# A change to a kernel

A Trainium2 kernel in raw Bass. Each change is traced through the code before it is run; then its result is given, and at the end why.

## The inputs

From the reference program:

~~~python
D_MODEL = 1024
BATCH = 1
SEQ = 512
DEPTH = 2
CHUNK = 64
Q_BLOCK = 128
HEAD_DIM = 64
N_HEADS_TOTAL = D_MODEL // HEAD_DIM
N_HEADS_B = N_HEADS_TOTAL // 4
N_HEADS_A = (N_HEADS_TOTAL - N_HEADS_B) // 2
N_HEADS_C = N_HEADS_TOTAL - N_HEADS_A - N_HEADS_B
DIFF_QK_DIM = HEAD_DIM // 2
DIFF_V_DIM = HEAD_DIM
WIDTH_A = N_HEADS_A * HEAD_DIM
WIDTH_B = N_HEADS_B * DIFF_V_DIM
WIDTH_C = N_HEADS_C * HEAD_DIM
B_QK_WIDTH = N_HEADS_B * 2 * DIFF_QK_DIM
D_MIX = WIDTH_A + WIDTH_B + WIDTH_C
IN_COLS = 3 * WIDTH_A + 2 * B_QK_WIDTH + WIDTH_B + 3 * WIDTH_C
LEFT_CHUNKS = 8
BAND = (LEFT_CHUNKS + 1) * CHUNK
REL_CLIP = 128
D_FF = 2816
NORM_EPS = 1e-6
NEG_INF = -1e30
FFN_RESIDUAL_WEIGHT = 0.5
N_META = 16
GROUP_HEAD_DIM = 64
D_MIX_2 = D_MODEL
ATTN_HEADS = 8
ATTN_HEAD_DIM = 64
D_ATTN = ATTN_HEADS * ATTN_HEAD_DIM
D_CONV = D_MIX_2 // 4
D_SC = D_MIX_2 - D_ATTN - D_CONV
CONV_KERNEL = 31
SC_KERNEL = 3
FFN_KERNEL = 3
RMS_EPS = 1e-6
LN_EPS = 1e-5
D_IN = sum(IN_SPLITS)
def setup_inputs(seed=0):
    out = dict(first_inputs(seed))
    for name, value in second_inputs(seed + 1).items():
        if name != "x":
            out[name + "_2"] = value
    return out
def setup_inputs(seed=0):
    import zlib
    import numpy as np
    out = dict(_drawn_inputs(seed))
    spreads = {}
    factors = {'diff_lambda_q1': 2.984,
     'diff_lambda_k1': 7.104,
     'a_dw_b_2': 4.28,
     'a_ln_g_2': 2.871,
     'a_ln_b_2': 8.0}
    for name, (base, spread) in spreads.items():
        noise = np.random.default_rng([zlib.crc32(name.encode()), seed]).standard_normal(out[name].shape)
        drawn = base * np.exp(spread * noise) if base else spread * noise
        out[name] = __import__('jax').numpy.asarray(drawn.astype(out[name].dtype))
    for name, factor in factors.items():
        out[name] = (out[name] * factor).astype(out[name].dtype)
    return out
~~~

## The kernel

This version passes the check below. Parts that the changes do not touch are left out, as marked.

~~~python
import math
from contextlib import ExitStack
import concourse.bass as bass
from concourse import mybir
F32 = mybir.dt.float32
F32R = mybir.dt.float32r
ALU = mybir.AluOpType
ACT = mybir.ActivationFunctionType
AX = mybir.AxisListType
P = 128
D = 1024
KD = D // P
FF = 2816
KF = FF // P
SEQ = 512
META = 16
LEAD = 4
LAYERS = 2
PAIR = 2 * P
# ... lines 20 to 31 left out
KINDS = "AAABBCCC"
# ... lines 33 to 37 left out
UNITS1 = 32
# ... lines 39 to 60 left out
QB = 5
# ... lines 62 to 103 left out
def schedule1():
    n = UNITS1
    steps = [Step() for s in range(n + LAG1 + 1)]
    for s, st in enumerate(steps):
        st.pv = []
# ... lines 109 to 114 left out
        if s > LAG1:
            st.pv = [s - LAG1 - 1]
            if st.pv[0] % 4 == 3:
                st.pairs = [st.pv[0] // 4]
# ... lines 119 to 126 left out
    for st in steps:
        st.parts = [st.tiles[0:2], st.tiles[2:4], st.tiles[4:]]
        st.done_in = [[g for g, t in part if t == 7] for part in st.parts]
        st.done = [g for part in st.done_in for g in part]
# ... lines 131 to 134 left out
    for st in steps:
# ... lines 136 to 143 left out
TEV1 = t_events1(STEPS1)
# ... lines 145 to 159 left out
def schedule2():
    steps = [Step() for s in range(UNITS2 + 3)]
    items = [("h", g, hf, t) for g in range(8, PW2) for hf in range(2) for t in range(8)]
    for s, st in enumerate(steps):
        st.sc = s if s < UNITS2 else None
        st.tr = s - 2 if 2 <= s < UNITS2 + 2 else None
        st.pv = s - 3 if s >= 3 else None
        st.vt = s // QB if s % QB == 1 and s < UNITS2 else None
        st.sums = SUMS_STEP.get(s, (None, None, None))
# ... lines 169 to 171 left out
        st.parts = [tiles[:a], tiles[a:c], tiles[c:]]
        st.pw = False
# ... lines 174 to 181 left out
    for st in steps:
        parts = [i for part in st.parts for i in part]
        st.halves = [(i[1], i[2]) for i in parts if i[0] == "h" and i[3] == 7]
        st.done = [g for g, hf in st.halves if hf == 1] + ([PW2] if ("w", 1, 1) in parts else [])
# ... lines 186 to 188 left out
    for st in steps:
# ... lines 190 to 197 left out
    return sum(k is not None for st in STEPS2[:step] for k in st.sums)
# ... lines 199 to 230 left out
def program(nc, I, out):
    with ExitStack() as ctx:
# ... lines 233 to 236 left out
        TM = SEQ + META
# ... lines 238 to 248 left out
        SS = sb("S", [P, 6, TM + META])
        S = [SS[:, i, :] for i in range(6)]
        r = sb("r", [P, TM])
        par = sb("par", [P, PAR_COLS])
        ident = sb("ident", [P, P])
# ... lines 254 to 267 left out
        tbias_dram = nc.dram_tensor("tbias_scratch", (LAYERS * 6, P, SEQ), F32).ap()
        rev_dram = nc.dram_tensor("rev_scratch", (LAYERS * 6, 640), F32).ap()
        ps = ctx.enter_context(nc.psum_tensor("ps", [P, 8, 512], F32))
# ... lines 271 to 285 left out
        m1 = Record()
        m1.ohi = ab("m1_ohi", [P, KD, SEQ], F32R)
        m1.olo = ab("m1_olo", [P, KD, SEQ], F32R)
        m1.q = [ab(f"m1_q{i}", [P, SEQ]) for i in range(2)]
        m1.k = [ab(f"m1_k{i}", [P, SEQ]) for i in range(2)]
        m1.vt = [ab(f"m1_vt{i}", [P, SEQ]) for i in range(2)]
        m1.v = [ab(f"m1_v{i}", [P, 4, P]) for i in range(2)]
        m1.w = [ab(f"m1_w{i}", [P, 4, SEQ]) for i in range(3)]
        m1.scan = ab("m1_scan", [P, 2, SEQ + 1])
        m1.pt = [ab(f"m1_pt{i}", [P, 2, 4, P]) for i in range(2)]
        m1.slope = ab("m1_slope", [P, 4, P], F32R)
        m1.nmax = [ab(f"m1_nmax{i}", [P, 4]) for i in range(3)]
        m1.sums = [ab(f"m1_sums{i}", [P, 4]) for i in range(3)]
        m1.inv = [ab(f"m1_inv{i}", [P, 4]) for i in range(3)]
        m1.c1 = [ab(f"m1_c1{i}", [P, 2]) for i in range(3)]
        m1.nlam = ab("m1_nlam", [P, 1])
        tb = y[:, :, :].rearrange("p k t -> p (k t)")[:, 0:6 * SEQ].rearrange("p (h c) -> p h c", h=6)
        m1.ob, m1.sqb, m1.rb = tb[:, 0:2, :], tb[:, 2:4, :], tb[:, 4:6, :]
# ... lines 304 to 323 left out
        m2.pt = [ab(f"m2_pt{i}", [P, 2, 4, P]) for i in range(2)]
# ... lines 325 to 375 left out
        def semaphores(b):
# ... lines 377 to 389 left out
            s.scores_free = sem(f"{b}_scores_free")
# ... lines 391 to 468 left out
        s_rev, s_revd, s_tbias, s_mask = sem("s_rev"), sem("s_revd"), sem("s_tbias"), sem("s_mask")
# ... lines 470 to 474 left out
        CR = 2
# ... lines 476 to 493 left out
        def gain(col, l, c):
            return par[:, bass.ds(l * KD + (col + c), 1)]
        def load_raw(sp, b, g, slot, src, shape):
# ... lines 497 to 499 left out
            sp.dma_start(dst, src.rearrange("(k p) c -> p k c", p=P)).then_inc(b.s.weights_landed[slot], 16)
        def split_hi(act, b, g, g2, slot, n=1024, into=None):
# ... lines 502 to 505 left out
            act.activation(into[:, 0:n], raw[slot][:, 0:n], ACT.Copy).then_inc(b.s.weights_hi, 1)
# ... lines 507 to 515 left out
        def tile_mm(pe, b, bank, slot, wcol, hi, lo, first, last):
            wh, wl = (whi[slot], wlo[slot]) if isinstance(slot, int) else slot
            wh, wl = wh[:, wcol:wcol + P], wl[:, wcol:wcol + P]
            for n, (t0, w) in enumerate(halves(b)):
                o = ps[:, bank + n, 0:w]
                pe.matmul(o, wh, hi[:, t0:t0 + w], start=first, stop=False)
# ... lines 522 to 556 left out
        def part_mm(pe, o, wh, wl, hi, lo, first, last):
            pe.matmul(o, wh, hi, start=first, stop=False)
# ... lines 559 to 580 left out
        def pe_first(pe, b, g, gb, tiles):
            def view(bank, h, apart=False):
                t0, w = IN[g][h]
                return ps[:, bank, t0:t0 + w] if b.nh == 1 and not apart else ps[:, bank + h, 0:w]
# ... lines 585 to 624 left out
        def act_norm(act, idx, bank, dst, bias=None):
            act.wait_ge(e.norm_sums, idx)
            src, log = (ps[:, bank, 0:dst.shape[1]], dst) if isinstance(bank, int) else (
                bank, dst.rearrange("p (a t) -> p a t", a=2))
            act.activation(log, src, ACT.Ln, bias=eps[:, :] if bias is None else bias,
# ... lines 630 to 636 left out
        def act_pre_norm(act, g, h):
            t0, w = IN[g][h]
            act_norm(act, pre(g, h), sum_bank(g, f"pre {h}") if KIND[g][1] == "1" else spare(g, h), r[:, t0:t0 + w])
            if KIND[g] == "F1":
                act.activation(ye[:, t0:t0 + w], ps[:, sum_bank(g, f"pre {h}"), 0:w], ACT.Copy,
                               bias=EPS * EPS * D / P, scale=EPS / P).then_inc(e.eps_made, 1)
        def act_x_hi(act, g, col, h, p):
# ... lines 644 to 646 left out
            for c in (2 * p, 2 * p + 1):
                ins = act.activation(xhi[:, c, t0:t0 + w], x[:, c, c0:c0 + w], ACT.Copy, scale=gain(col, LAYER[g], c))
# ... lines 649 to 672 left out
        def pool_y(pool, b, g):
            def add(dst, src):
                pool.tensor_tensor(dst, dst, src, ALU.add).then_inc(e.y_summed, 1)
# ... lines 676 to 696 left out
        def act_yevac(act, b, g, m, post_col):
# ... lines 698 to 704 left out
            for o in range(2):
                c = 2 * m + o
                ins = act.activation(tview(b, y[:, c, OFF[g]:OFF[g] + b.T]), pview(b, obank(g, m, o)), ACT.Copy,
                                     scale=gain(post_col, LAYER[g], c))
            ins.then_inc(e.out_free, 1)
        def act_ypart(act, b, g, gb, nq, m, h, post_col):
# ... lines 711 to 720 left out
            b0, step = obank(g, m, 0) + h, obank(g, m, 1) - obank(g, m, 0)
            for o in range(2):
                ins = act.activation(sq[o][:, t0:t0 + w], ps[:, b0 + o * step, 0:w], ACT.Square)
            ins.then_inc(e.y_squared, 1)
            for o in range(2):
                c = 2 * m + o
                ins = act.activation(y[:, c, y0:y0 + w], ps[:, b0 + o * step, 0:w], ACT.Copy,
# ... lines 728 to 771 left out
            sp.dma_start(xin[:, 0:2, :], tokens[:, 0:2, :]).then_inc(s_ld[1], 16)
            load_raw(sp, b, f.gb(0), 0, up_rows(0, 0), (4, PAIR))
            load_raw(sp, b, f.gb(0) + 1, 1, up_rows(0, 1), (4, PAIR))
            sp.dma_start(raw2[:, :].rearrange("p (k c) -> p k c", k=4),
                         up_rows(0, 2).rearrange("(k p) c -> p k c", p=P)).then_inc(s_raw2, 16)
            sp_params(sp)
            sp.dma_start(relin[:, :], I["rel_bias"].rearrange("l h r -> (l h) r")).then_inc(s_ld[3], 16)
            for i, n_ in enumerate(["diff_lambda_q1", "diff_lambda_k1", "diff_lambda_q2", "diff_lambda_k2"]):
                sp.dma_start(lam_in[:, i, :, :].rearrange("p l d -> p (l d)"),
                             I[n_].rearrange("l d -> (l d)").partition_broadcast(P)).then_inc(s_ld[4], 16)
            load_raw(sp, b, f.gb(0) + 3, 1, up_rows(0, 3), (4, PAIR))
            with nc.allow_non_contiguous_dma(reason="sixteen forget biases"):
                sp.dma_start(bf[:, :], I["b_forget_2"].rearrange("l h -> h l")).then_inc(s_ld[5], 16)
        def sp_ffn(sp, b, l, f, first=False):
            def up_rows(i, q):
                W = f.gate if q < 2 else f.up
                return W[bass.ds(l * D + (q % 2) * 512, 512), bass.ds(i * PAIR + f.upoff * (q // 2), PAIR)]
            if first:
                sp_first(sp, b, f, up_rows)
                for q in range(4):
                    load_raw(sp, b, f.gb(l) + 4 + q, q % 2, up_rows(1, q), (4, PAIR))
                sp.wait_ge(s_rev, 2)
                sp.dma_start(rev_dram, rev[:, :]).then_inc(s_revd, 16)
            with sp.Fori(2 if first else 0, UP_ITERS) as i:
                for q in range(4):
# ... lines 797 to 809 stand in the diff
            first = q % 2 == 0
            if first:
                pe.wait_ge(b.s.hidden_free, f.ev(l) + 2 * i + q // 2 + 1)
            apart = isinstance(i, int) and i == 0 and not b.conv
            for o in range(2):
                if o == 1 and between is not None:
                    between()
                for kk in range(4):
                    k = 4 * (q % 2) + kk
                    bank, wcol = 4 * (q // 2) + 2 * o, kk * PAIR + o * P
                    if apart:
                        for h, (t0, w) in enumerate(IN[0]):
                            ins = part_mm(pe, ps[:, bank + h, 0:w], whi[q % 2][:, wcol:wcol + P],
                                          wlo[q % 2][:, wcol:wcol + P], xhi[:, k, t0:t0 + w], xlo[:, k, t0:t0 + w],
                                          False, kk == 3)
                        continue
                    ins = tile_mm(pe, b, bank, q % 2, wcol,
                                  xhi[:, k, :], xlo[:, k, :], first and kk == 0, not first and kk == 3)
            ins.then_inc(b.s.granules_done, 1)
        def pe_strassen(pe, b, l, f, i, q, count):
            n = f.hb(l) // KF
            pe.wait_ge(b.s.weights_split, f.gb(l) + 4 * i + q + 1 + CR)
            pe.wait_ge(b.s.sums_split, STRASSEN_GRAN * n + count)
            pe.wait_ge(b.s.t_lo, 4 * n + 4)
# ... lines 834 to 836 left out
            b0, s2 = 4 * (q // 2), q % 2
# ... lines 838 to 847 left out
            for a in range(2):
                kp = 2 * (q % 2) + a
                for bank, h, first, last, wt, mv in (
# ... lines 851 to 857 left out
                    ins = part_mm(pe, ps[:, b0 + bank, h * hw:h * hw + hw], *wt, *mv,
                                  s2 == 0 and a == 0 and first, s2 == 1 and a == 1 and last)
# ... lines 860 to 938 left out
        def act_ffn(act, b, g, f):
# ... lines 940 to 943 left out
            def first_tap(i, up):
                for o in range(2):
                    act.wait_ge(b.s.up_in, 2 * f.hb(l) + 4 * i + 2 * up + o + 1)
                    act.activation(S[2 + 2 * up + o][:, 0:b.T], S[o][:, 2:2 + b.T], ACT.Copy,
                                   scale=tap(l, 2, 2 * i + o, up)).then_inc(b.s.last_tap, 1)
            n = f.hb(l) // KF
            def sums_hi(count, q):
                act.wait_ge(b.s.sums_made, STRASSEN_GRAN * n + count)
                act.activation(sumhi[q % 2][:, :], wsum[:, :], ACT.Copy).then_inc(b.s.sums_hi, 1)
            def hidden_hi(k):
                act.wait_ge(b.s.hidden_done, f.hb(l) + k + 1)
                act.activation(hhi[:, k, 0:b.T], hf[:, k, 0:b.T], ACT.Copy,
                               scale=-1.0 if k >= 2 * FIRST and k % 2 == 0 else 1.0).then_inc(b.s.hidden_hi, 1)
            def blocks_hi(i, q, count):
                act.wait_ge(b.s.weights_landed[q % 2], 16 * (f.gb2(l) + 2 * i + q // 2) + 16)
                act.wait_ge(b.s.granules_done, gb + 4 * i + q + 1)
                act.activation(blocks(whi[q % 2]), blocks(raw[q % 2]), ACT.Copy).then_inc(b.s.weights_hi, 1)
                sums_hi(count, q)
            def corner(i):
                act.wait_ge(b.s.granules_done, gb + 4 * i + 4 + CR)
                act.wait_ge(b.s.hidden_free, f.ev(l) + 2 * i + 1 + CR)
                act.activation(S[0][:, SEQ // 2:SEQ], ps[:, 4, 0:SEQ // 2], ACT.Copy).then_inc(b.s.corner_out, 1)
            def x_scaled():
                for c in range(KD):
                    ins = act.activation(xg[:, c, :], x[:, c, OFF[g]:OFF[g] + SEQ], ACT.Copy,
                                         scale=gain(PRE[KIND_AT[g]], l, c))
                ins.then_inc(b.s.x_scaled, 1)
            def t_hi(*cs):
                for c in cs:
                    j = T_ORDER[c]
                    act.wait_ge(b.s.t_made, 4 * n + c + 1)
                    act.activation(thi[:, j, :, :], tsum[:, j, :, :], ACT.Copy).then_inc(b.s.t_hi, 1)
# ... lines 976 to 981 left out
            def hidden(i):
# ... lines 983 to 985 left out
                for o in range(2):
                    act.wait_ge(b.s.hidden_done, f.hb(l) + 2 * i + o + 1)
                    act.activation(hhi[:, bass.ds(2 * i + o, 1), 0:b.T].rearrange("p a t -> p (a t)"),
                                   S[4 + o][:, 0:b.T], ACT.Copy).then_inc(b.s.hidden_hi, 1)
# ... lines 990 to 1039 left out
        def out_hi(act, b, g, gb, gb2, qs, j):
# ... lines 1041 to 1051 left out
            elif m == late and q == 0:
                act.wait_ge(b.s.pv_done, (LAYER[g] + 1) * (UNITS1 if b.n == 1 else UNITS2))
            split_hi(act, b, gb + j, gb2 + j // 2, j % 2, n, into)
        def act_out(act, b, g, gb, gb2, qs, first=2):
# ... lines 1056 to 1065 left out
            for j in range(nq * late):
                if j == nq:
                    act.preload_act_table_set("natural_log_exp_and_others")
                if first <= j + 2 < nq * late + 2 * (KIND[g][0] == "F"):
# ... lines 1070 to 1125 left out
        def dve_ffn(dve, b, g, f, ch):
# ... lines 1127 to 1148 left out
            def combine(count):
                hw = SEQ // 2
                b0, d = 4, 4
                def both(bank):
                    return ps[:, b0 + bank, :].rearrange("p (a t) -> p a t", a=2)
# ... lines 1154 to 1165 left out
                ch(dve.tensor_tensor(S[d][:, hw:SEQ], ps[:, b0 + 2, hw:SEQ], u[:, 0, :], ALU.add))
# ... lines 1167 to 1234 left out
            def hidden(i):
                dve.wait_ge(b.s.silu_done, f.hb(l) + 2 * i + 2)
                dve.tensor_tensor(hf[:, bass.ds(2 * i, 2), 0:SEQ], SS[:, 4:6, 0:SEQ], SS[:, 2:4, 0:SEQ],
# ... lines 1238 to 1252 left out
            def own_lo(i):
                for o in range(2):
                    dve.wait_ge(b.s.hidden_hi, f.hb(l) + 2 * i + o + 1)
                    h = bass.ds(2 * i + o, 1)
# ... lines 1257 to 1336 left out
        def dve_out(dve, b, g, gb, qs, ch, first=2):
            nq = len(qs)
            for j in range(first, DOWN_PAIRS * nq):
# ... lines 1340 to 1352 left out
        def act_first(act):
# ... lines 1354 to 1363 left out
            act.activation(whi[2][:, :], raw2[:, :], ACT.Copy).then_inc(b1.s.weights_hi, 1)
# ... lines 1365 to 1367 left out
                for p in range(4):
                    act_x_square(act, 0, h, p)
        def tap(l, k, chunk, up):
            return par[:, bass.ds(l * 132 + chunk + (PAR_FCW + 44 * k + 22 * up), 1)]
        def ffn1(which):
            g0 = 0 if which == 0 else FFN_GRAN + MIX1_GRAN
            return Ffn(
                gb=lambda l: l * b1.GL + g0,
                gb2=lambda l: l * (b1.GL // 2) + g0 // 2,
                ev=lambda l: l * b1.evf_layer + 2 * UP_ITERS * which, hb=lambda l: l * 2 * KF + KF * which,
                gate=I[f"ffn{which + 1}_w_gate"].rearrange("l d f -> (l d) f"),
                up=I[f"ffn{which + 1}_w_up"].rearrange("l d f -> (l d) f"), upoff=0,
                down=I[f"ffn{which + 1}_w_down"].rearrange("l f d -> (l f) d"))
        f1, f2 = ffn1(0), ffn1(1)
        mgb = lambda l: l * b1.GL + FFN_GRAN
        mgb2 = lambda l: l * (b1.GL // 2) + FFN_GRAN // 2
        win1 = I["w_in"].rearrange("l d f -> (l d) f")
        wout1 = I["w_out"].rearrange("l d f -> (l d) f")
        def sp_mix1(sp, l):
            b = b1
            for p in range(8):
                for j in range(3):
                    g = 3 * p + j
                    src = win1[bass.ds(l * D, D), QKV1[p][j]:QKV1[p][j] + P]
# ... lines 1392 to 1398 stand in the diff
                                         s_tb[h // 2], 16)
            sp_wout(sp, b, l, mgb(l) + 24, wout1)
        def sp_wout(sp, b, l, gb, W):
            for m in range(DOWN_PAIRS):
                for q in range(2):
                    src = W[bass.ds(l * D + q * 512, 512), m * PAIR:(m + 1) * PAIR]
                    load_raw(sp, b, gb + 2 * m + q, q, src, (4, PAIR))
        def gbank1(g):
            return g if g < 4 else g % 2
        def sbank(u, h, m):
            return 4 + 2 * h + m if KINDS[u // 4] == "B" else 4 + 2 * (u % 2) + h
# ... lines 1410 to 1415 stand in the diff
            U = l * UNITS1
            TE = l * len(TEV1)
            def gtile(g, t):
                if t == 0:
                    pe.wait_ge(s.weights_split, mgb(l) + g + 1 + CR)
                    if g > 3:
                        pe.wait_ge(s.columns_out, l * 24 + g + 1)
                ins = tile_mm(pe, b, gbank1(g), g % 2, t * P, xhi[:, t, :], xlo[:, t, :], t == 0, t == 7)
                if t == 7:
                    ins.then_inc(s.granules_done, 1)
            def otile(g, t):
                q = g - 24
                o, kk = (t // 4, t % 4) if q == 0 else (t % 2, t // 2)
                if t == 0:
                    pe.wait_ge(s.weights_split, mgb(l) + g + 1 + CR)
                if q == 0 and kk == 0:
                    pe.wait_ge(s.columns_out, l * 24 + 23 + o + CR)
                k = 4 * q + kk
                if o == 0 or q == 0:
                    pe.wait_ge(s.o_hi_out, l * 8 + k + 2)
                    pe.wait_ge(s.o_lo_out, l * 8 + k + 2)
                    if KINDS[k] == "B":
                        pe.wait_ge(s.b_lo, l + 1)
                ins = tile_mm(pe, b, obank(sub, 0, o), g % 2, kk * PAIR + o * P, m1.ohi[:, k, :], m1.olo[:, k, :],
                              k == 0, k == 7)
                if t == 7:
                    ins.then_inc(s.granules_done, 1)
            def fill(tiles):
                for g, t in tiles:
                    (gtile if g < 24 else otile)(g, t)
            def scores(u):
# ... lines 1447 to 1452 stand in the diff
                    for m in range(maps):
                        a = 64 * h + rows * m
                        ins = pe.matmul(ps[:, sbank(u, h, m), 0:n], m1.q[p % 2][a:a + rows, P * j:P * j + P],
                                        m1.k[p % 2][a:a + rows, 0:n], start=True, stop=(maps == 1))
                if kind == "B":
                    pe.wait_ge(s.slopes, l + 1)
                    for h in range(2):
                        for m in range(2):
                            ins = pe.matmul(ps[:, sbank(u, h, m), 0:n], m1.slope[:, 2 * (p - 3) + h, :],
                                            distr[:, SEQ - n:SEQ], start=False, stop=True)
                ins.then_inc(s.scores_done, 1)
            def vtrans(p):
                e = TEV1["v", p]
                pe.wait_ge(s.columns_out, l * 24 + 3 * p + 3 + CR)
                pe.wait_ge(s.transposed_out, TE + e + 1)
                for t in range(4):
                    ins = pe.transpose(ps[:, 2, P * t:P * t + P], m1.vt[p % 2][:, P * t:P * t + P], ident[:, :])
                ins.then_inc(s.transposed, 1)
            def ptrans(u, h):
# ... lines 1472 to 1480 stand in the diff
                pe.wait_ge(s.transposed_out, TE + TEV1["p", u, 1] + 2)
                if u == 0:
                    pe.wait_ge(s.columns_out, l * 24 + 4 + CR)
                if j == 0:
                    pe.wait_ge(s.o_hi_out, l * 8 + p + 1)
                    pe.wait_ge(s.o_lo_out, l * 8 + p + 1)
                for t in range(j + 1):
                    for h in range(2):
                        ins = pe.matmul(ps[64 * h:64 * h + 64, 3, P * j:P * j + P],
                                        m1.v[p % 2][:, t, 64 * h:64 * h + 64], m1.pt[u % 2][:, h, t, :],
                                        start=(t == 0), stop=(t == j))
                ins.then_inc(s.pv_done, 1)
            def norm_sums(c):
                pe.wait_ge(s.b_act_steps, l * 2 + 1)
                pe.wait_ge(s.transposed_out, TE + TEV1["x", c] + 1)
                ins = pe.matmul(ps[:, 2, :], bd[:, :], m1.sqb[:, c, :], start=True, stop=True)
                ins.then_inc(s.transposed, 1)
            if l == 0:
                pe_constants(pe)
            pe_first(pe, b, sub, mgb(l), [[(gbank1(g), t * P, t, t == 0, t == 7) for t in range(8)] for g in range(3)])
# ... lines 1501 to 1506 stand in the diff
                    fill(st.tiles[4:])
                if st.sc is not None:
# ... lines 1509 to 1518 stand in the diff
                    norm_sums(0)
                if st.vt is not None:
                    vtrans(st.vt)
                if st.sc != 0:
                    fill(st.parts[2])
                if st.extra is not None:
                    norm_sums(1)
            for t in range(4, 8):
                otile(25, t)
            pe_out(pe, b, sub, mgb(l) + 24, OUT_Q, m1.ohi, m1.olo, begun=1)
        def act_mix1(act, l):
            b, s = b1, b1.s
            sub = l * 3 + 1
            U = l * UNITS1
            TE = l * len(TEV1)
            def hi_split(g):
                split_hi(act, b, mgb(l) + g, mgb2(l) + g // 2, g % 2)
            hi_split(3)
            split_hi(act, b, mgb(l) + 4, mgb2(l) + 2, 0, into=whi[0])
            act_pre_norm(act, sub, 0)
            act_pre_norm(act, sub, 1)
            def outputs(p_):
                act.wait_ge(s.pv_done, U + 4 * p_ + 4)
                if KINDS[p_] == "B":
                    act.activation(m1.ob[:, p_ - 3, :], ps[:, 3, :], ACT.Copy).then_inc(s.o_hi_out, 1)
                    if p_ == 4:
                        act.wait_ge(s.o_hi_out, l * 8 + p_ + 2)
                        act.activation(m1.sqb[:, :, :], m1.ob[:, :, :], ACT.Square).then_inc(s.b_act_steps, 1)
                else:
                    act.activation(m1.ohi[:, p_, :], ps[:, 3, :], ACT.Copy).then_inc(s.o_hi_out, 1)
            def transposed(v, h):
                nn = unit1(v)[3]
# ... lines 1551 to 1558 stand in the diff
                    act.wait_ge(s.max_done, l * MAX1 + u + 1)
                    for i in range(2):
                        w = m1.w[u % 3][:, i, 0:n]
                        ins = act.activation(w, w, ACT.Exp, bias=m1.nmax[u % 3][:, i:i + 1],
                                             accum_out=m1.sums[u % 3][:, i:i + 1])
                    ins.then_inc(s.exp_done, 1)
                    return
                act.wait_ge(s.transposed, TE + TEV1["p", u - 3, 1] + 1)
                for h in range(2):
                    act.wait_ge(s.max_done, l * MAX1 + 12 + 2 * (u - 12) + h + 1)
                    for m in range(2):
                        ins = act.activation(m1.w[u % 3][:, 2 * m + h, 0:n], ps[:, sbank(u, h, m), 0:n], ACT.Exp,
                                             bias=m1.nmax[u % 3][:, 2 * h + m:2 * h + m + 1],
                                             accum_out=m1.sums[u % 3][:, 2 * m + h:2 * m + h + 1])
                ins.then_inc(s.exp_done, 1)
                act.wait_ge(s.exp_done, U + u + 1)
                act.sem_inc(s.scores_free, 1)
            def sigmoids(u):
                p, j, kind, n = unit1(u)
                w = m1.w[u % 3]
                act.wait_ge(s.scores_done, U + u + 1)
                act.wait_ge(s.transposed, TE + TEV1["p", u - 3, 1] + 1)
                S_ = ps[:, sbank(u, 0, 0):sbank(u, 0, 0) + 2, 0:n]
                act.activation(w[:, 0:2, 0:n], S_, ACT.Sigmoid)
                act.activation(w[:, 2:4, 0:n], S_, ACT.Sigmoid, scale=-1.0).then_inc(s.exp_done, 1)
                act.wait_ge(s.exp_done, U + u + 1)
                act.sem_inc(s.scores_free, 1)
            for h in range(4):
                ins = act.activation(m1.slope[:, h, :], ident[:, :], ACT.Copy, scale=-SLOPE[h])
            ins.then_inc(s.slopes, 1)
# ... lines 1589 to 1601 stand in the diff
                    outputs(p_)
                for g in st.done_in[1]:
                    if g < 24:
                        hi_split(g + 2)
                if st.vt is not None:
                    act.wait_ge(s.transposed, TE + TEV1["v", st.vt] + 1)
                    act.activation(m1.v[st.vt % 2][:, :, :].rearrange("p a b -> p (a b)"), ps[:, 2, :],
                                   ACT.Copy).then_inc(s.transposed_out, 1)
                for g in st.done_in[2]:
                    if g < 24:
                        hi_split(g + 2)
                if st.extra is not None:
                    for c in range(2):
                        act.wait_ge(s.transposed, TE + TEV1["x", c] + 1)
                        act.activation(m1.rb[:, c, :], ps[:, 2, :], ACT.Ln, bias=eps[:, :],
                                       scale=1.0 / 64).then_inc(s.transposed_out, 1)
                    act.wait_ge(s.transposed_out, TE + TEV1["x", 1] + 2)
                    act.activation(m1.rb[:, :, :], m1.rb[:, :, :], ACT.Exp, scale=-0.5).then_inc(s.b_act_steps, 1)
                if n_step == B_NORM + 2:
                    act.wait_ge(s.b_scaled, l + 1)
                    for c in range(2):
                        ins = act.activation(m1.ohi[:, 3 + c, :], m1.ob[:, c, :], ACT.Copy,
                                             scale=par[:, bass.ds(l + PAR_SUBLN, 1)])
                    ins.then_inc(s.b_hi, 1)
            act_out(act, b, sub, mgb(l) + 24, mgb2(l) + 12, OUT_Q)
        def dve_mix1(dve, l, ch):
            b, s = b1, b1.s
            sub = l * 3 + 1
            U = l * UNITS1
            TE = l * len(TEV1)
            def evac(g):
# ... lines 1633 to 1635 left out
                factor = (B_SCALE if KINDS[p] == "B" else 0.125) if j == 0 else 1.0
# ... lines 1637 to 1643 left out
            ch(dve.tensor_copy(m1.nlam[:, 0:1], nlam[:, bass.ds(l, 1)]))
            def weights(u):
                p, j, kind, n = unit1(u)
                w, inv, c1 = m1.w[u % 3], m1.inv[u % 3], m1.c1[u % 3]
                dve.wait_ge(s.exp_done, U + u + 1)
# ... lines 1649 to 1654 left out
            def probabilities(u):
# ... lines 1656 to 1658 left out
                if kind != "B":
                    dve.wait_ge(s.exp_done, U + u + 1)
# ... lines 1661 to 1666 left out
                elif kind == "B":
# ... lines 1668 to 1685 left out
            def logits(u):
# ... lines 1687 to 1693 left out
                dve.wait_ge(s.scores_done, U + u + 1)
                if kind == "A":
                    if u >= 3:
                        dve.wait_ge(s.transposed, TE + TEV1["p", u - 3, 1] + 1)
                    b0 = sbank(u, 0, 0)
                    ch(dve.tensor_tensor(w[:, 0:2, 0:n], ps[:, b0:b0 + 2, 0:n], tb[:, 2 * p:2 * p + 2, SEQ - n:SEQ],
                                         ALU.add))
                    ch.wait()
                    dve.sem_inc(s.scores_free, 1)
                    dve.tensor_reduce(nmax[:, 0:2], w[:, 0:2, 0:n], AX.X, ALU.max, negate=True).then_inc(s.max_done, 1)
                else:
                    for h in range(2):
                        b0 = sbank(u, h, 0)
                        dve.tensor_reduce(nmax[:, 2 * h:2 * h + 2], ps[:, b0:b0 + 2, 0:n], AX.X, ALU.max,
                                          negate=True).then_inc(s.max_done, 1)
            def outputs(p_):
                dve.wait_ge(s.o_hi_out, l * 8 + p_ + 2)
                if KINDS[p_] == "B":
# ... lines 1712 to 1715 left out
            for n_step, st in enumerate(STEPS1):
                last = n_step - 1 if 0 < n_step <= UNITS1 else None
                if last is not None:
                    if KINDS[last // 4] == "B":
# ... lines 1720 to 1722 left out
                if st.sc is not None and KINDS[st.sc // 4] != "C":
                    logits(st.sc)
                if last is not None and KINDS[last // 4] == "B":
# ... lines 1726 to 1738 left out
                if n_step == B_NORM + 4:
                    dve.wait_ge(s.b_scaled, l + 1)
                    dve.wait_ge(s.b_hi, l + 1)
                    dve.scalar_tensor_tensor(out=m1.olo[:, 3:5, :], in0=m1.ob[:, :, :],
                                             scalar=par[:, bass.ds(l + PAR_SUBLN, 1)],
# ... lines 1744 to 1761 left out
        def sp_mix2(sp, l):
            for g in range(OUT2):
                if g == PW2:
                    load_raw(sp, b2, g2b(l) + g, g % 2, pw2[bass.ds(l * 2 * P, 2 * P), :], (2, PAIR))
# ... lines 1766 to 1768 left out
                load_raw(sp, b2, g2b(l) + g, g % 2, win2[bass.ds(row, D), c0:c0 + P], (8, P))
            for m in range(DOWN_PAIRS):
                for j, q in enumerate(OUT2_ORDER):
                    src = wout2[bass.ds(l * D + q * 512, 512), m * PAIR:(m + 1) * PAIR]
                    load_raw(sp, b2, g2b(l) + OUT2 + 2 * m + j, j, src, (4, PAIR))
# ... lines 1774 to 1789 left out
        def pe_mix2(pe, l):
            b, s = b2, b2.s
            sub = 3 * LAYERS + 2 * l
            U = l * UNITS2
            TE = l * len(TEV2)
# ... lines 1795 to 1831 left out
            def omm(m, o, k, first, last):
                j = OUT2_ORDER.index(k // 4)
                wcol = (k % 4) * PAIR + o * P
                return tile_mm(pe, b, obank(sub, m, o), j if m == 0 else home(sub, m, j), wcol, m2.ohi[:, k, :],
                               m2.olo[:, k, :], first, last)
            def otile(o, k):
# ... lines 1838 to 1842 left out
                elif k == 0:
                    pe.wait_ge(s.exp_done, U + UNITS2)
                return omm(0, o, k, k == 0, k == 3)
            def scores(u):
# ... lines 1847 to 1850 left out
                else:
                    pe.wait_ge(s.exp_done, U + u)
# ... lines 1853 to 1871 left out
            def vtrans(p, n_step):
                e = TEV2["v", p]
                pe.wait_ge(s.columns_out, l * NCOL + QKV2[p] + 3 + CR)
                pe.wait_ge(s.transposed_out, TE + e + 1)
                pe.wait_ge(s.sums_read, XE + sums_before(n_step) + 1)
                pe.transpose(ps[0:2 * META, 7, 0:P], m2.vt16[p % 2][:, :], ident[:, :])
                for t in range(4):
                    t0 = META + P * t
                    ins = pe.transpose(ps[:, 2, P * t:P * t + P], m2.vt[p % 2][:, t0:t0 + P], ident[:, :])
# ... lines 1881 to 1883 left out
            def ptrans(u, h, n_step):
                p, qb, t0, nq, n = unit2(u)
                if h == 0:
                    pe.wait_ge(s.probs_done, U + u + 1)
                pe.wait_ge(s.transposed_out, TE + TEV2["p", u, h] + 1)
                if h == 0:
                    bank, c0 = tail_bank(qb)
                    if bank == 6:
                        pe.wait_ge(s.sums_read, XE + sums_before(n_step) + 1)
                    ins = pe.transpose(ps[0:2 * META, bank, c0:c0 + P], m2.wf[u % 3][:, 0:2 * META], ident[:, :])
                for t in range(qb):
                    ins = pe.transpose(ps[:, 2, P * t:P * t + P],
                                       m2.w[u % 3][:, h, META + P * t:META + P * t + P], ident[:, :])
                ins.then_inc(s.transposed, 1)
            def pv(u):
                p, qb, t0, nq, n = unit2(u)
                pe.wait_ge(s.transposed_out, TE + TEV2["p", u, 1 if qb else 0] + 2)
                if qb == 0:
                    pe.wait_ge(s.transposed_out, TE + TEV2["v", p] + 2)
                if qb < 2:
                    pe.wait_ge(s.o_hi_out, l * 8 + 2 * p + qb + 1)
                c0 = P * max(qb - 1, 0)
                ins = pe.matmul(ps[:, 3, c0:c0 + nq], m2.v16[p % 2][:, :], m2.pt16[u % 2][:, 0:nq],
                                start=True, stop=(qb == 0))
                for t in range(qb):
                    for h in range(2):
                        ins = pe.matmul(ps[64 * h:64 * h + 64, 3, c0:c0 + nq], m2.v[p % 2][:, t, 64 * h:64 * h + 64],
                                        m2.pt[u % 2][:, h, t, :], start=False, stop=(t == qb - 1))
                ins.then_inc(s.pv_done, 1)
            def sums(k, n_step):
# ... lines 1914 to 1923 left out
                if n_step >= UNITS2:
                    pe.wait_ge(s.exp_done, U + UNITS2)
                if n_step > UNITS2:
                    pe.wait_ge(s.transposed_out, TE + TEV2["p", UNITS2 - 1, 0] + 2)
                for bank, (t0, w) in zip((SUMS_BANK, SUMS_BANK + 1), halves(b)):
                    for j, src in enumerate(srcs):
                        ins = pe.matmul(ps[:, bank, 0:w], mat[:, 0:P], src[:, t0:t0 + w],
# ... lines 1931 to 1941 left out
            for n_step, st in enumerate(STEPS2):
                if st.tr is not None:
                    ptrans(st.tr, 0, n_step)
# ... lines 1945 to 1947 left out
                if st.pv is not None:
                    pv(st.pv)
                if st.sums[0] is not None:
                    sums(st.sums[0], n_step)
                if st.tr is not None and unit2(st.tr)[1] > 0:
                    ptrans(st.tr, 1, n_step)
# ... lines 1954 to 1966 left out
            pe.wait_ge(s.transposed_out, TE + len(TEV2) + 1)
# ... lines 1968 to 1982 left out
        def act_mix2(act, l):
            b, s = b2, b2.s
            sub = 3 * LAYERS + 2 * l
            U = l * UNITS2
            TE = l * len(TEV2)
# ... lines 1988 to 2001 left out
            for g in range(2, 8):
                if g > 2:
                    hi_split(g + 2)
                if g == 3:
                    act.wait_ge(s.forget_sums, l + 1)
                    for a in (0, 64):
                        ins = act.activation(m2.nfx[a:a + 8, :], m2.nf, ACT.Copy)
# ... lines 2009 to 2013 left out
            def transposed(v, h):
                p, qb, t0, nq, n = unit2(v)
                act.wait_ge(s.transposed, TE + TEV2["p", v, h] + 1)
                if h == 0 and v >= 2:
                    act.wait_ge(s.pv_done, U + v - 1)
                if h == 0:
                    src = ps[0:2 * META, 6, 0:P] if qb == QB - 1 else ps[0:2 * META, 2, 3 * P:4 * P]
                    ins = act.activation(m2.pt16[v % 2][:, :], src, ACT.Copy)
                if qb:
                    ins = act.activation(m2.pt[v % 2][:, h, 0:qb, :].rearrange("p a b -> p (a b)"),
                                         ps[:, 2, 0:P * qb], ACT.Copy)
                ins.then_inc(s.transposed_out, 1)
            def norm(u):
                n = unit2(u)[4]
                act.wait_ge(s.inv_done, U + u + 1)
                for h in range(2):
                    w = m2.w[u % 3][:, h, 0:n]
                    ins = act.activation(w, w, ACT.Copy, scale=m2.inv[u % 3][:, h:h + 1])
                ins.then_inc(s.probs_done, 1)
            def exps(u):
                n = unit2(u)[4]
                act.wait_ge(s.max_done, U + u + 1)
                if u >= 3:
                    v = u - 3
                    act.wait_ge(s.transposed, TE + TEV2["p", v, 1 if unit2(v)[1] else 0] + 1)
# ... lines 2039 to 2043 left out
            def outputs(v):
                p, qb, t0, nq, n = unit2(v)
                if qb in (0, QB - 1):
                    act.wait_ge(s.pv_done, U + v + 1)
                    dst, src = (y[:, p, 0:META], ps[:, 3, 0:META]) if qb == 0 else (y[:, p, META:TM], ps[:, 3, :])
                    act.activation(dst, src, ACT.Copy).then_inc(s.o_hi_out, 1)
            def square(c):
                t = head_tile(c)
                if c == 3:
                    act.wait_ge(s.head_scaled, l * 8 + 2)
                    act.wait_ge(s.pv_done, U + UNITS2)
# ... lines 2055 to 2077 left out
            def hi(c):
                act.wait_ge(s.head_scaled, l * 8 + HEADS_ORDER.index(c) + 1)
                act.activation(m2.ohi[:, c, :], y[:, c, :], ACT.Copy,
                               scale=gain(PAR_HEADG, l, c)).then_inc(s.head_hi, 1)
            def pw_out(o):
                act.wait_ge(s.granules_done if o else s.pw_done, g2b(l) + PW2 + 1 + CR if o else l + 1)
                act.activation(tview(b, y[:, 4 + o, :]), pview(b, 0), ACT.Copy).then_inc(s.pw_out, 1)
            for n_step, st in enumerate(STEPS2):
# ... lines 2086 to 2110 left out
                if st.vt is not None:
                    act.wait_ge(s.transposed, TE + TEV2["v", st.vt] + 1)
                    act.activation(m2.v16[st.vt % 2][:, :], ps[0:2 * META, 7, 0:P], ACT.Copy)
                    act.activation(m2.v[st.vt % 2][:, :, :].rearrange("p a b -> p (a b)"), ps[:, 2, :],
                                   ACT.Copy).then_inc(s.transposed_out, 1)
                if st.pv is not None:
                    if st.pv == UNITS2 - 1:
                        square(3)
                    outputs(st.pv)
# ... lines 2120 to 2126 left out
                if n_step == LN_STEP + 3:
                    act.wait_ge(s.ln_scaled, l + 1)
                    for c in range(2):
                        ins = act.activation(aconv[:, c, :], aconv[:, c, :], ACT.Silu,
                                             bias=par[:, bass.ds(l * 2 + (PAR_LNB + c), 1)],
                                             scale=par[:, bass.ds(l * 2 + (PAR_LNG + c), 1)])
                    ins.then_inc(s.ln_silu, 1)
                    act.wait_ge(s.ln_silu, 2 * l + 1)
                    act.activation(m2.ahi[:, :, :], aconv[:, :, :], ACT.Copy).then_inc(s.ln_silu, 1)
# ... lines 2136 to 2142 left out
        def dve_mix2(dve, l, ch):
            b, s = b2, b2.s
            sub = 3 * LAYERS + 2 * l
            U = l * UNITS2
            TE = l * len(TEV2)
# ... lines 2148 to 2165 left out
            def evac(g):
                dve.wait_ge(s.granules_done, g2b(l) + g + 1 + CR)
                rows = 8 if g == 0 else P
                src = ps[0:rows, gbank(g):gbank(g) + 2, 0:b.w]
# ... lines 2170 to 2173 left out
                if g in QKV2:
                    ins = dve.scalar_tensor_tensor(out=dst, in0=src, scalar=0.125, in1=rr, op0=ALU.mult, op1=ALU.mult)
                else:
                    ins = dve.tensor_tensor(dst, src, rr, ALU.mult)
# ... lines 2178 to 2195 left out
            def short_conv(c, part):
# ... lines 2197 to 2199 left out
                for k in ((2,), (1,), (0,))[part]:
                    w = par[:, bass.ds(l * 6 + (PAR_SCW + 2 * k + c), 1)]
# ... lines 2202 to 2211 left out
            def depthwise(n):
                for t, c in DW_OPS[dw_at[0]:dw_at[0] + n]:
                    w = par[:, bass.ds(l * 2 * TAPS + (PAR_DW + 2 * t + c), 1)]
                    src, dst = apad[:, c, t:t + TM], aconv[:, c, :]
                    if t == 0:
                        dve.tensor_scalar(dst, src, w, par[:, bass.ds(l * 2 + (PAR_DWB + c), 1)], ALU.mult,
                                          ALU.add).then_inc(s.dw_taps, 1)
                    else:
                        dve.wait_ge(s.dw_taps, l * len(DW_OPS) + 2 * (t - 1) + c + 1)
                        dve.scalar_tensor_tensor(out=dst, in0=src, scalar=w, in1=dst, op0=ALU.mult,
# ... lines 2222 to 2233 left out
            dve.tensor_scalar(m2.u, m2.u, bf[:, bass.ds(l, 1)], None, ALU.add).then_inc(s.forget_in, 1)
# ... lines 2235 to 2259 left out
            def largest(u):
                n = unit2(u)[4]
                dve.wait_ge(s.scores_done, U + u + 1)
# ... lines 2263 to 2273 left out
            for n_step, st in enumerate(STEPS2):
                if 0 < n_step <= UNITS2:
                    u = n_step - 1
                    dve.wait_ge(s.exp_done, U + u + 1)
# ... lines 2278 to 2373 left out
        def pool_masks(pool):
            pool.memset(ident[:, :], 0.0).then_inc(s_mask, 1)
            pool.wait_ge(s_mask, 1)
            pool.affine_select(out=ident[:, :], in_=ident[:, :], compare_op=ALU.not_equal, fill=1.0, base=0,
# ... lines 2378 to 2391 left out
        def dve_setup(dve, ch):
# ... lines 2393 to 2396 left out
            for b in (b1, b2):
                dve.sem_inc(b.s.hidden_free, CR)
                dve.sem_inc(b.s.columns_out, CR)
                dve.sem_inc(b.s.scores_free, CR)
# ... lines 2401 to 2462 left out
        def act_constants(act):
            act.wait_ge(s_const, 1)
            act.activation(identr[:, :], ident[:, :], ACT.Copy).then_inc(s_round, 1)
            for i in range(4):
                a = 32 * i
                act.activation(sel[a:a + 32, :], ident[a:a + 32, a:a + 8], ACT.Copy).then_inc(s_round, 1)
# ... lines 2469 to 2471 left out
            act.activation(negr[:, :], negc[:, :], ACT.Copy).then_inc(s_round, 1)
            act.activation(distr[:, :], dist[:, :], ACT.Copy).then_inc(s_round, 1)
        def pe_setup(pe):
# ... lines 2475 to 2477 left out
            for h, ld in enumerate((s_ld[1], s_ld[6])):
                if h == 1:
                    pe.wait_ge(s_ld[0], 16 * 6)
                    pe.transpose(ps[:, 7, 0:PSIZE[0]], prow[0][0:PSIZE[0], :],
                                 ident[0:PSIZE[0], 0:PSIZE[0]]).then_inc(s_pt, 1)
                pe.wait_ge(ld, 16)
                for c in range(KD):
                    if h == 1 and c == 6:
                        pe.wait_ge(s_pc, 1)
                    for a in range(2):
                        t0 = P * (2 * (c % 2) + a)
                        ins = pe.transpose(ps[:, 4 * h + c // 2, t0:t0 + P], xin[:, 2 * h + a, P * c:P * c + P],
                                           ident[:, :])
                    if c % 2:
                        ins.then_inc(s_xt, 1)
        def pe_params(pe):
            pe.wait_ge(s_ld[2], 16 * NLD_PAR)
            pe.wait_ge(e.x_new, 2)
            for c in range(KD):
                ins = pe.transpose(ps[:, 1, META * c:META * c + META], metain[:, P * c:P * c + P],
                                   ident[0:META, 0:META])
            ins.then_inc(s_xt, 1)
            pe.wait_ge(e.x_new, 4)
            for i in range(1, 6):
                n_ = PSIZE[i]
                c0 = PCOL[i] - PSIZE[0]
                pe.transpose(ps[:, 3, c0:c0 + n_], prow[i][0:n_, :], ident[0:n_, 0:n_]).then_inc(s_pt, 1)
# ... lines 2505 to 2510 left out
        def _(sp):
            for l in range(LAYERS):
                sp_ffn(sp, b1, l, f1, first=(l == 0))
# ... lines 2514 to 2540 left out
        def _(act):
# ... lines 2542 to 2550 left out
            for a in range(4):
                for h in range(2 if a < 2 else 1):
                    act.wait_ge(s_ot, 2 * a + h + 1)
                    act.activation(xout[:, a, 512 * h:512 * h + 512], ps[:, 2 * a + h, :], ACT.Copy).then_inc(s_oh, 1)
# ... lines 2555 to 2569 left out
        def _(pe):
# ... lines 2571 to 2580 left out
            for a in range(4):
                for h in range(2):
                    for c in range(4):
# ... lines 2584 to 2587 left out
                        ins = pe.transpose(ps[:, 2 * a + h, P * c:P * c + P], x[:, 4 * h + c, t0:t0 + P], ident[:, :])
# ... lines 2589 to 2610 left out
~~~

## The check

Each version is built for the chip and then run in the instruction-level simulator with its race detector on. The run must end, and the outputs must be finite and agree with the reference within bounds. A version can fail by a data race, a semaphore race, a deadlock, NaN or inf, wrong values, a read of memory that it has not written, or a refusal by the build. The simulator fills memory that was never written with NaN and refuses most reads of bytes that still belong to an earlier tile.

## Change 1, to the kernel above

~~~diff
--- before.py
+++ after.py
@@ -797,13 +797,14 @@
                     load_raw(sp, b, f.gb(l) + 4 * i + q, q % 2, up_rows(i, q), (4, PAIR))
             if first:
                 sp.wait_ge(s_revd, 16)
-                b0 = rev_dram[0:1, P - 1:P]
-                src = bass.AP(tensor=b0.tensor, offset=b0.offset, ap=[[640, 12], [-1, P], [1, SEQ]])
-                sp.dma_start(tbias_dram, src).then_inc(s_tbias, 16)
             for m in range(DOWN_PAIRS):
                 for q, k in enumerate(DOWN_Q):
                     src = f.down[bass.ds(l * FF + q * 512, k * P), m * PAIR:(m + 1) * PAIR]
                     load_raw(sp, b, f.gb(l) + UP_GRAN + 6 * m + q, q % 2, src, (k, PAIR))
+                    if first and m == 1:
+                        b0 = rev_dram[2 * q:2 * q + 1, P - 1:P]
+                        src = bass.AP(tensor=b0.tensor, offset=b0.offset, ap=[[640, 2], [-1, P], [1, SEQ]])
+                        sp.dma_start(tbias_dram[2 * q:2 * q + 2, :, :], src).then_inc(s_tbias, 16)
         def pe_up_granule(pe, b, l, f, i, q, between=None):
             g = f.gb(l) + 4 * i + q
             pe.wait_ge(b.s.weights_split, g + 1 + CR)
@@ -1392,7 +1393,7 @@
                     load_raw(sp, b, mgb(l) + g, g % 2, src, (8, P))
                 if p == 1:
                     sp.wait_ge(e.norm_sums, pre(3 * l + 1, 1))
-                    sp.wait_ge(s_tbias, 16)
+                    sp.wait_ge(s_tbias, 6 * 16)
                     for h in (0, 2, 4):
                         sp.dma_start(tb[:, h:h + 2, :],
                                      tbias_dram[l * 6 + h:l * 6 + h + 2, :, :].rearrange("h p c -> p h c")).then_inc(
@@ -1410,6 +1411,10 @@
         def unit1(u):
             p, j = divmod(u, 4)
             return p, j, KINDS[p], P * (j + 1)
+        def apart(u):
+            return all(KINDS[v // 4] != "B" for v in (u + 1, u + 2) if v < UNITS1)
+        def tbank(u, h):
+            return 4 + 2 * ((u + 1) % 2) if h == 1 and apart(u) else 2
         def pe_mix1(pe, l):
             b, s = b1, b1.s
             sub = l * 3 + 1
@@ -1447,6 +1452,8 @@
                 p, j, kind, n = unit1(u)
                 pe.wait_ge(s.columns_out, l * 24 + 3 * p + 2 + CR)
                 pe.wait_ge(s.scores_free, U + u + (2 if "B" in KINDS[p] + KINDS[max(u - 1, 0) // 4] else 1))
+                if u >= 3 and apart(u - 3):
+                    pe.wait_ge(s.transposed_out, TE + TEV1["p", u - 3, 1] + 2)
                 maps = 2 if kind == "B" else 1
                 rows = 64 // maps
                 for h in range(2):
@@ -1472,9 +1479,13 @@
                 p, j, kind, n = unit1(u)
                 if h == 0:
                     pe.wait_ge(s.probs_done, U + u + 1)
-                pe.wait_ge(s.transposed_out, TE + TEV1["p", u, h] + 1)
+                if h == 1 and apart(u):
+                    pe.wait_ge(s.scores_free, U + min(u + 2, UNITS1) + CR)
+                else:
+                    pe.wait_ge(s.transposed_out, TE + TEV1["p", u, h] + 1)
                 for t in range(j + 1):
-                    ins = pe.transpose(ps[:, 2, P * t:P * t + P], m1.w[u % 3][:, h, P * t:P * t + P], ident[:, :])
+                    ins = pe.transpose(ps[:, tbank(u, h), P * t:P * t + P], m1.w[u % 3][:, h, P * t:P * t + P],
+                                       ident[:, :])
                 ins.then_inc(s.transposed, 1)
             def pv(u):
                 p, j, kind, n = unit1(u)
@@ -1501,6 +1512,10 @@
             for st in STEPS1:
                 for u in st.tr:
                     ptrans(u, 0)
+                    if apart(u):
+                        ptrans(u, 1)
+                for u in st.pv:
+                    pv(u)
                 if st.sc == 0:
                     fill(st.tiles[:4])
                     pe_pre_sum(pe, sub, 1)
@@ -1509,10 +1524,9 @@
                     scores(st.sc)
                 if st.sc != 0:
                     fill(st.parts[0])
-                for u in st.pv:
-                    pv(u)
                 for u in st.tr:
-                    ptrans(u, 1)
+                    if not apart(u):
+                        ptrans(u, 1)
                 if st.sc != 0:
                     fill(st.parts[1])
                 if st.extra is not None:
@@ -1551,8 +1565,8 @@
                 act.wait_ge(s.transposed, TE + TEV1["p", v, h] + 1)
                 if v >= 2:
                     act.wait_ge(s.pv_done, U + v - 1)
-                act.activation(m1.pt[v % 2][:, h, :, :].rearrange("p a b -> p (a b)")[:, 0:nn], ps[:, 2, 0:nn],
-                               ACT.Copy).then_inc(s.transposed_out, 1)
+                act.activation(m1.pt[v % 2][:, h, :, :].rearrange("p a b -> p (a b)")[:, 0:nn],
+                               ps[:, tbank(v, h), 0:nn], ACT.Copy).then_inc(s.transposed_out, 1)
             def exps(u):
                 p, j, kind, n = unit1(u)
                 if kind == "A":
@@ -1589,13 +1603,16 @@
             for n_step, st in enumerate(STEPS1):
                 for v in st.tr:
                     transposed(v, 0)
+                    if apart(v):
+                        transposed(v, 1)
                 for g in st.done_in[0]:
                     if g < 24:
                         hi_split(g + 2)
                 if st.sc is not None and KINDS[st.sc // 4] == "C":
                     sigmoids(st.sc)
                 for v in st.tr:
-                    transposed(v, 1)
+                    if not apart(v):
+                        transposed(v, 1)
                 if st.sc is not None and KINDS[st.sc // 4] != "C":
                     exps(st.sc)
                 for p_ in st.pairs:
~~~

### Trace

1. The diff, in order.
 - sp_ffn: one 12-row copy rev_dram to tbias_dram becomes one 2-row copy per q at m == 1, each adding 16 to s_tbias.
 - sp_mix1: the s_tbias wait goes from 16 to 96.
 - New helpers `apart(u)` and `tbank(u, h)`.
 - scores: an added transposed_out wait for unit u-3.
 - ptrans: for h == 1 with apart, the transposed_out wait is replaced by a scores_free wait, and the destination bank becomes 4 or 6.
 - PE step order: ptrans(u,1) moves early when apart, and pv moves before scores.
 - ACT: `transposed` reads tbank, and its h == 1 call moves early when apart.

2. Bias copies. The weight index `6 * m + q` and `q * 512` over FF = 2816 give six q values (five of 4 blocks, one of 2). Rows 2q and 2q+1 for q = 0..5 cover 0..11, which is LAYERS * 6. The source offset is 2q*640 + 127 with steps 640, -1, 1; for q = 0 this is the old start, and for q = 5 the rows are 10 and 11. The largest column is 127 + 511 = 638, inside 640. The destination has shape (2, 128, 512), as the source does. `sp.wait_ge(s_revd, 16)` stays ahead of all six, so rev_dram is written first.

3. Could the 96 be met with one copy still out? The Trainium skill's DMA page warns that with several DMAs in flight on one semaphore an intermediate value proves nothing, and only the full count does. Six copies add exactly 96, issued once because `first` holds only for l == 0. The wait takes the full total, and no partial wait is printed. Layer 1 waits for the same 96, already reached. Closed.

4. Values of `apart`. KINDS makes units 0-11 A, 12-19 B, 20-31 C. apart is true for u = 0..9 (9 looks at 10, 11), false for 10..18 (18 looks at 19, B), and true for 19..31; 30 looks at 31 only and 31 at nothing. tbank(u,1): u=0 gives 6, u=1 gives 4, u=9 gives 4, u=19 gives 4, u=30 gives 6, u=31 gives 4. Otherwise bank 2.

5. The write into 4 or 6. Units of kind A or C use the pair 4+2*(u%2). Unit u's second transpose lands in the first bank of unit u+1's pair. Is unit u+1 still being read there? The wait is `U + min(u + 2, UNITS1) + CR`. dve_setup adds CR = 2, and each unit adds one, so u=0 needs 2 units freed (0 and 1), u=9 needs 11 (0..10), u=19 needs 21 (0..20), u=30 and u=31 need all 32. For A the increment follows `ch.wait()` after the DVE read; for B and C it follows the wait on exp_done, attached to the last read. So the reader has finished.

6. Next writer of that bank. Unit u+3 shares the parity of u+1. scores(u+3) waits `TE + TEV1["p", u, 1] + 2`, the value pv(u) also uses for that copy being out. Checks: scores(3) in 6,7 waits on unit 0 (bank 6); scores(12), a B writer of banks 4..7, waits on unit 9 (bank 4); scores(22) in 4,5 waits on unit 19 (bank 4). Between them, scores(u+2) uses the other pair unless B, and the B case is what apart excludes. For unit 19 the neighbours 20 and 21 use 4,5 and 6,7; unit 20 is freed by step 5's count.

7. Does bank 2 lose protection? ptrans(u,1) off bank 2 needs no earlier bank-2 read out. The next bank-2 writers, ptrans(u+1,0), vtrans and norm_sums, each wait transposed_out at their own index + 1, hence after every earlier event's copy. The order of events among PE transposes stays p0, p1, x0, v, x1 with one unit per step; ACT's increments stand as p0, p1, v, x0, x1, which is the same order as long as no step has both v and x. The bodies of t_events1 and st.tr are left out, and TEV1 itself is not altered.

8. Could the earlier ptrans(u,1) read w before head 1 is ready? h == 0 waits `probs_done >= U + u + 1`, one count per unit, and h == 1 follows on the same queue. The body of `probabilities` is left out; the count in use covers both heads.

9. Deadlock by moved waits. The w buffers turn by three and exps wait on u-3, which fits ptrans(u) at step u+2; the line setting st.tr is left out. At PE step u+2 ptrans(u,1) needs unit u+1 freed. For A that is DVE logits(u+1) in step u+1, waiting on scores(u+1) and on transpose u-2, both issued by PE earlier. For C it is ACT sigmoids in step u+1, ahead of transposed(u,1) in step u+2. No cycle. Middle trip u=25: ptrans needs 27 freed; sigmoids(26) waits transposed(23,1), issued at PE step 25. It clears.

10. pv before scores. pv(v) at step v+3 waits for transposed(v,1), which ACT performs in step v+2. For non-apart v this is after sigmoids(v+2) or before exps(v+2), whose scores PE issued at step v+2. For j == 0, pv waits o_hi_out and o_lo_out for the previous pair. ACT `outputs` runs in the step of pv(4p+3), one step earlier, and its exps there need that step's scores, which PE issues without further need of `outputs`. The DVE call for `outputs` is left out. A cycle would require it to come after logits of the following step, and no printed line shows that.

11. pt slots. ACT transposed(v,h) waits `pv_done >= U + v - 1`, so pv(v-2) is finished; PE issues it at step v+1. The early h == 1 copy keeps this wait and writes its own h half.

12. The end of the phase. Unit 31's bank 4 copy precedes pv(31) through its wait, and PE runs the rest of pe_out after pv(31). Tail otiles wait columns_out 23 + o, matching granules 22 and 23 in banks 0 and 1; obank's body is left out. Layer 1 then starts with u < 3 unguarded, which pv(31) covers.

13. Operand rules. A transpose of fp32 into a [128,128] slice of bank 4 or 6 from SBUF is legal for TensorE, and ACT may read those banks. Up to 512 columns fill one bank exactly. The PSUM page of the Trainium skill makes a collision a matter of bank × quadrant; pv in bank 3, scores in the other pair and scores h=1 in bank 5 or 7 stay apart from it.

14. Weighing. No printed line leaves an access open. The riskiest new access is ptrans(u,1) into unit u+1's score bank, closed before by `s.scores_free, U + min(u + 2, UNITS1) + CR` and after by the u-3 wait in scores. The residual risk lies in left-out DVE ordering and the event table. The forecast is that the version passes.

Verdict before the run: it passes the check (chance of passing: 84 in 100).

### Result

The version passed the check. It also gave the right result on a Trainium2 chip.

## Why change 1 passed

A near version failed with a data race:

~~~text
PsumBankConflict: PSUM bank conflict (core 0): DVE READ(ps) and the earlier PE WRITE(ps) both use PSUM bank 4, partitions 0-31, and nothing orders them: the earlier instruction is PE instruction #2404 and engine DVE is only synchronized with PE instructions through #2386.
Prior Instruction I-11325 :  PE Matmult wait:S[b1_scores_free]>=4 out=[dt.float32@ps_set+2048:[[4096, 128], [1, 128]]] in=[dt.float32@ident_set:[[128, 128], [1, 128]], dt.float32@m1_w1_set+512:[[2048, 128], [1, 128]]] start_tensor_calc=True stop_tensor_calc=True is_transpose=True tile_size=(128, 128) tile_position=(0, 0) 
[cut]
~~~

From that version to this one:

~~~diff
--- before.py
+++ after.py
@@ -1481,5 +1481,5 @@
                     pe.wait_ge(s.probs_done, U + u + 1)
                 if h == 1 and apart(u):
-                    pe.wait_ge(s.scores_free, U + min(u + 2, UNITS1) + 1)
+                    pe.wait_ge(s.scores_free, U + min(u + 2, UNITS1) + CR)
                 else:
                     pe.wait_ge(s.transposed_out, TE + TEV1["p", u, h] + 1)
~~~

`ptrans(u, 1)` now writes the first score bank of unit u+1, so PE must not start before that unit's scores have been read out. The wait `pe.wait_ge(s.scores_free, U + min(u + 2, UNITS1) + CR)` ensures this. `dve.sem_inc(b.s.scores_free, CR)` starts the count at CR = 2, so the wait needs u+2 units freed, which are units 0 to u+1 (all 32 for u = 31, by the `min`).

The near version added 1 instead. Its message shows a PE transpose into `ps_set+2048`, bank 4, reading `m1_w1_set+512` under `S[b1_scores_free]>=4`. That fits u = 1, h = 1 of layer 0: 1+2+1 = 4, which the two initial counts and units 0 and 1 already reach. Unit 2 has its scores in banks 4 and 5, and nothing makes the transpose wait for DVE's read of them. The DVE instruction is likely the `tensor_tensor` in `logits(2)`; the message names only a DVE read of `ps`. With CR the wait is 5, three units freed, and the DVE increment stands after the read's `ch.wait()`.

The code's initial count decides the threshold; the PSUM page makes the overlap a hazard per bank and quadrant. The bank's later reuse is closed by the wait in `scores` on `TEV1["p", u - 3, 1] + 2`, and `apart` excludes every unit with a unit of kind B among the next two, since the scores of kind B fill banks 4 to 7.

The trace in hindsight. The forecast was right. Step 5 decided it: it counts CR = 2 as an offset and finds units 0 to u+1 freed, exactly what the near version's +1 loses by one unit. Step 6 closes the bank's next writer. Steps 7, 9 and 10 rest partly on left-out lines: the event table, the line that sets `st.tr`, the value of LAG1 and the DVE call of `outputs`. Step 8 rests on the left-out body of `probabilities`. The simulator pass settles the doubts about deadlock and event order for the check, and the chip run gave the right result.

To carry over. When a transpose is moved into a bank that another unit's scores use, recount the wait on the free semaphore with its initial increments included, and name the last unit whose read the threshold proves finished.
